# A change to a kernel

A Trainium2 kernel in raw Bass. Each change is traced through the code before it is run; then its result is given, and at the end why.

## The inputs

From the reference program:

~~~python
D_MODEL = 1024
BATCH = 1
SEQ = 1024
DEPTH = 1
DEC_BATCH = 8
DEC_SEQ = 8
PAST_LEN = 8192
PAGE_SIZE = 128
DN_HEADS = 8
DN_HD = 128
DN_DIM = DN_HEADS * DN_HD
QKV_DIM = 3 * DN_DIM
CONV_W = 4
DN_CHUNK = 64
POOL_WINDOWS = (2, 4, 8, 16)
POOL_GROUPS = 4
POOL_DIM = D_MODEL
POOL_GD = POOL_DIM // POOL_GROUPS
POOL_MAX = 16
MEM_LEN = 256
CA_HEADS = 4
CA_HD = D_MODEL // CA_HEADS
MOE_GROUPS = 8
MOE_EPG = 8
MOE_EXPERTS = MOE_GROUPS * MOE_EPG
MOE_TOPK = 2
MOE_FF = D_MODEL // 4
MOE_BLOCK = 128
N_IN = QKV_DIM + DN_DIM + 2 * DN_HEADS + POOL_DIM + 2 * D_MODEL
LN_EPS = 1e-5
NORM_EPS = 1e-6
kernel_name = "hybrid_deltanet_pool_hmoe_decoder_step"
~~~

The reference program's inputs, by name, type and shape:

~~~text
x_prompt: float32 [1, 1024, 1024]
x_sample: float32 [8, 8, 1024]
cache_mem_k: float32 [1, 8, 256, 4, 256]
cache_mem_v: float32 [1, 8, 256, 4, 256]
state_delta: float32 [1, 8, 8, 128, 128]
state_conv: float32 [1, 8, 3, 3072]
state_pool: float32 [1, 8, 15, 1024]
mem_prompt: float32 [1, 256, 1024]
w_in: float32 [1, 1024, 7184]
w_conv: float32 [1, 4, 3072]
a_log: float32 [1, 8]
dt_bias: float32 [1, 8]
w_onorm: float32 [1, 128]
w_pool: float32 [1, 4, 256, 256]
pool_scale: float32 [1, 1024]
w_out: float32 [1, 1024, 1024]
ln1_g: float32 [1, 1024]
ln1_b: float32 [1, 1024]
w_cq: float32 [1, 1024, 1024]
w_ck: float32 [1, 1024, 1024]
w_cv: float32 [1, 1024, 1024]
w_co: float32 [1, 1024, 1024]
ln2_g: float32 [1, 1024]
ln2_b: float32 [1, 1024]
w_router_group: float32 [1, 1024, 8]
w_router_expert: float32 [1, 1024, 64]
w_gate: float32 [1, 64, 1024, 256]
w_up: float32 [1, 64, 1024, 256]
w_down: float32 [1, 64, 256, 1024]
ln3_g: float32 [1, 1024]
ln3_b: float32 [1, 1024]
~~~

## The kernel

This version passes the check below. Parts that the changes do not touch are left out, as marked.

~~~python
from contextlib import ExitStack
import numpy as np
import concourse.bass as bass
from concourse import mybir
ALU = mybir.AluOpType
ACT = mybir.ActivationFunctionType
F32 = mybir.dt.float32
BF16 = mybir.dt.bfloat16
I32 = mybir.dt.int32
U32 = mybir.dt.uint32
AX_X = mybir.AxisListType.X
P = 128
D = 1024
KC = D // P
SEQ, NB, DS = 1024, 8, 8
NS = NB * DS
T = SEQ + NS
NT = SEQ // P + 1
H, HD = 8, 128
QKV = 3 * H * HD
CW = 4
POOLW = (2, 4, 8, 16)
PG = 256
PM = 16
MEM = 256
CAH, CAD = 4, 256
EG, EPG, E, FF = 8, 8, 64, 256
O_Z = QKV
O_A = O_Z + H * HD
O_P = O_A + 2 * H
O_GA = O_P + D
O_GB = O_GA + D
ALPHA = 2.0 ** 0.25
LN_EPS = 1e-5
NORM_EPS = 1e-6
LEVELS = 7
SLEVELS = 3
SEGS = ((0, 512), (512, 512), (1024, 64))
BLK = 64
# ... lines 40 to 47 stand in the diff
    return P if t < NT - 1 else NS
def constants():
    i = np.arange(P)
    level = np.zeros((P, LEVELS, P), np.float32)
    for n in range(LEVELS):
        s = 1 << n
        same = (i[:, None] // (2 * s)) == (i[None, :] // (2 * s))
        level[:, n] = same & ((i[:, None] // s) % 2 == 1) & ((i[None, :] // s) % 2 == 0)
    block8 = (i[:, None] // DS == i[None, :] // DS).astype(np.float32)
    upper = (i[:, None] <= i[None, :]).astype(np.float32)
    ident = np.eye(P, dtype=np.float32)
    ones = np.ones((P, P), np.float32)
    inseq = (i[:, None] // DS == np.arange(NB)[None, :]).astype(np.float32)
    early = np.ones((P, len(POOLW), PM), np.float32)
    for g, w in enumerate(POOLW):
        for t in range(w):
            early[:, g, t] = w / (t + 1)
    eps = np.tile(np.array([NORM_EPS, NORM_EPS * HD, LN_EPS, 1.0], np.float32), (P, 1))
    parts = [eps, ident, upper, ones, upper * block8, block8, inseq, early.reshape(P, -1), level.reshape(P, -1)]
    return np.concatenate(parts, axis=1)
C_EPS = 0
C_ID, C_UP, C_ONE, C_UP8, C_BLK8 = (4 + n * P for n in range(5))
C_SEQ = 4 + 5 * P
C_EARLY = C_SEQ + NB
# ... lines 72 to 77 left out
def routing_constants():
# ... lines 79 to 82 left out
    parts = [strict, row * np.arange(EG), row * np.arange(E), valid, row * np.arange(NMAX) * BLK,
             row * np.arange(NBLK // RND) * RND, i[:, None]]
    return np.concatenate([p.astype(np.float32) for p in parts], axis=1)
NMAX = -(-T // BLK)
# ... lines 87 to 90 left out
RC_ROUND = RC_START + NMAX
RC_PART = RC_ROUND + NBLK // RND
# ... lines 93 to 95 left out
def phase_a(nc, A, O, M):
    with ExitStack() as ctx:
        def sb(name, shape, dt=F32):
            return ctx.enter_context(nc.sbuf_tensor(name, shape, dt))
        def sem(name):
            return ctx.enter_context(nc.semaphore(name))
# ... lines 102 to 210 left out
        def _(pe):
# ... lines 212 to 273 left out
            for g in range(4):
                base = U_POOL + g * PER_G
                def project(w, first):
                    for c in range(2):
                        for s, (at, n) in enumerate(SEGS):
                            b = begin(first + 3 * c + s)
                            for k in range(KC):
                                mm = nc.tensor.matmul(b[:, 0:n], w[:, k, c * P:(c + 1) * P], M.xT[:, k, at:at + n],
# ... lines 282 to 296 left out
                for c in range(2):
                    for s, (at, n) in enumerate(SEGS):
                        b = begin(base + 13 + 3 * c + s)
                        for k in range(2):
                            mm = nc.tensor.matmul(b[:, 0:n], wpool[:, k, c * P:(c + 1) * P], pooled[:, k, at:at + n],
# ... lines 302 to 304 left out
        def _(act):
# ... lines 306 to 308 left out
            for t in range(NT + 2):
                n = nrow(t)
                for half in range(2):
# ... lines 312 to 317 left out
                    nc.scalar.copy(dst, v).then_inc(unit_out, 1)
            b = leave(U_PAR)
            nc.scalar.copy(M.par[:, :], b[:, 0:R_ALL]).then_inc(unit_out, 1)
            for half in range(2):
                b = leave(U_SC + half)
                n = (CW - 1) * NB
                nc.scalar.copy(M.stateT[:, 12 * half:12 * half + 12, :], b[:, 0:12 * n].rearrange("p (c n) -> p c n", n=n)
                               ).then_inc(unit_out, 1)
            for half in range(2):
                b = leave(U_SP + half)
                n = (PM - 1) * NB
                nc.scalar.copy(statep[:, 4 * half:4 * half + 4, :], b[:, 0:4 * n].rearrange("p (c n) -> p c n", n=n)
# ... lines 330 to 333 left out
            nc.scalar.copy(ab[:, 0:NT - 1, :], b[:, 0:np_].rearrange("p (t n) -> p t n", n=2 * H))
            nc.scalar.copy(ab[0:NS, NT - 1, :], b[0:NS, np_:np_ + 2 * H]).then_inc(unit_out, 1)
# ... lines 336 to 345 left out
            nc.scalar.copy(M.scal[:, :, S_GC:S_GC + 8], b[:, 0:np_].rearrange("p (t h) -> p h t", h=H))
            nc.scalar.copy(M.scal[0:NS, :, S_GC + 8], b[0:NS, 128:128 + H])
            nc.scalar.copy(gl[:, 0:NT - 1, :], b[:, 64:64 + np_].rearrange("p (t h) -> p t h", h=H))
            nc.scalar.activation(M.scal[:, :, S_EGLS:S_EGLS + 8], b[:, 192:256].rearrange("p (b h) -> p h b", h=H), ACT.Exp)
            nc.scalar.activation(M.scal[:, :, S_EGL:S_EGL + 8], b[:, 64:64 + np_].rearrange("p (t h) -> p h t", h=H), ACT.Exp)
            nc.scalar.copy(gl[0:NS, NT - 1, :], b[0:NS, 136:136 + H]).then_inc(unit_out, 1)
# ... lines 352 to 354 left out
            for i in range(4):
                if i >= 2:
                    act.wait_ge(kv_out[i % 2], 16)
                for half in range(2):
                    b = leave(U_KV + 2 * i + half)
                    nc.scalar.copy(kvrow[:, i % 2, half * 512:(half + 1) * 512], b[:, :]).then_inc(unit_out, 1)
# ... lines 361 to 364 left out
            for g in range(4):
# ... lines 366 to 368 left out
                for c in range(2):
                    for s, (at, n) in enumerate(SEGS):
                        b = leave(base + 3 * c + s)
                        if at < SEQ:
                            nc.scalar.copy(praw[:, c, PM - 1 + at:PM - 1 + at + n], b[:, 0:n]).then_inc(unit_out, 1)
                        else:
                            nc.scalar.copy(psam[:, c, :, PM - 1:], b[:, 0:n].rearrange("p (b l) -> p b l", b=NB)
                                           ).then_inc(unit_out, 1)
                b = leave(base + 6)
                nc.scalar.copy(ptok[:, g * PG:(g + 1) * PG], b[0:NS, 0:PG])
                nc.scalar.copy(ptail[:, g * PG:(g + 1) * PG], b[0:PM - 1, PG:2 * PG]).then_inc(unit_out, 1)
                if g:
                    act.wait_ge(merged_ready, g)
                for c in range(2):
                    for s, (at, n) in enumerate(SEGS):
                        b = leave(base + 7 + 3 * c + s)
                        nc.scalar.activation(gate[:, c, at:at + n], b[:, 0:n], ACT.Tanh, scale=0.5).then_inc(unit_out, 1)
                act.wait_ge(dve_step, DVE_ALL + 1)
                for c in range(2):
                    for s, (at, n) in enumerate(SEGS):
                        b = leave(base + 13 + 3 * c + s)
                        nc.scalar.activation(M.mT[:, 2 * g + c, at:at + n], b[:, 0:n], ACT.Copy,
# ... lines 391 to 398 left out
        def _(dve):
            link_sem = ctx.enter_context(nc.semaphore("a_link"))
            link_n = [0]
            def link(ins):
                link_n[0] += 1
                ins.then_inc(link_sem, 1)
                dve.wait_ge(link_sem, link_n[0])
# ... lines 406 to 408 left out
            link(v.tensor_tensor(u[:, :, :], ab[:, :, 0:H], dtb[:, :].unsqueeze(1).to_broadcast((P, NT, H)), ALU.add))
# ... lines 410 to 412 left out
            link(v.tensor_tensor(u[:, :, :], u[:, :, :], u2[:, :, :], ALU.add))
# ... lines 414 to 419 left out
            link(v.tensor_scalar(M.scal[:, :, S_BETA:S_BETA + 9], ab[:, :, H:2 * H].rearrange("p t h -> p h t"),
                                 0.5, 0.5, ALU.mult, ALU.add))
# ... lines 422 to 431 left out
            link(v.tensor_scalar(M.par[:, R_ON:R_ALL], M.par[:, R_ON:R_ALL], 0.25 * float(HD) ** 0.5, None, ALU.mult))
            for g in range(4):
# ... lines 434 to 443 left out
                for lev in range(g + 1):
                    d = 1 << lev
                    lo = 2 * d - 1
                    for c in range(2):
# ... lines 448 to 451 left out
                        v.tensor_tensor(dc[:, lo:], a[:, c, lo:PM - 1 + SEQ], a[:, c, lo - d:PM - 1 + SEQ - d], ALU.add)
                    sd = pw_as if lev % 2 == 0 else pw_bs
                    link(v.tensor_tensor(sd[:, :, :, lo:], s[:, :, :, lo:], s[:, :, :, lo - d:PM - 1 + DS - d], ALU.add))
# ... lines 455 to 465 left out
                for c in range(2):
                    last = v.scalar_tensor_tensor(pooled[:, c, SEQ:T].rearrange("p (b l) -> p b l", b=NB), pw_as[:, c, :, PM - 1:],
                                                  1.0 / w, psam[:, c, :, PM - 1:], ALU.mult, ALU.subtract)
                last.then_inc(pooled_ready, 1)
                dve.wait_ge(pooled_ready, g + 1)
                dve.wait_ge(unit_out, base + PER_G)
                v.scalar_tensor_tensor(M.mT[:, 2 * g:2 * g + 2, :], gate[:, :, :], 1.0, M.mT[:, 2 * g:2 * g + 2, :],
                                       ALU.add, ALU.mult).then_inc(merged_ready, 1)
            dve.wait_ge(merged_ready, 4)
GROUPS = (("0", 4, LEVELS), ("1", 4, LEVELS), ("s", 1, SLEVELS))
def steps_b():
    pe, dv, ac, pl = [], [], [], []
    dv += ["head", "pack", "conv1", "conv0", "silu1", "silu0", "conv2", "silu2", "nk", "nq"]
    ac += ["cst", "tanh1", "tanh0", "sqk", "sqq", "tanh2", "rk", "rq"]
    for g, c, levels in GROUPS:
        pe += ["T" + g, "M" + g]
        dv += ["row" + g, "dec" + g, "A" + g, "PT" + g]
        ac += ["eA" + g, "eT" + g, "eR" + g]
        pl += ["tri" + g, "eB" + g, "eM" + g, "qg" + g]
        for n in range(levels):
            pe += [f"Z{g}{n}"] + ([f"W{g}{n}"] if n else [])
            dv += [f"X{g}{n}"]
            ac += [f"Z{g}{n}"] if n else []
            pl += [f"off{g}{n}"]
        pe += ["w" + g]
        ac += ["w" + g]
        if g == "s":
            pe += ["us", "vs", "vt", "os", "kvs"]
            ac += ["ut", "vn"]
            dv += ["vnT", "vexp", "oTs", "Ss"]
            pl += ["sdec"]
        else:
            for i in range(c):
                pe += [f"v{g}{i}", f"kv{g}{i}", f"o{g}{i}"]
                ac += [f"v{g}{i}"]
                dv += [f"S{g}{i}"]
            ac += ["o" + g]
    ac += ["tz", "tga", "sqo", "ro"]
    dv += ["z", "final"]
    return pe, dv, ac, pl
class Steps:
# ... lines 507 to 513 left out
    def last(self, h, name):
        return h * self.per_head + (self.start - self.per_head + self.names.index(name) + 1)
# ... lines 516 to 523 left out
def fill_steps(n, done, steps, budget):
    budget[0] += n
    count = 0
    while done + count < steps and budget[0] > 0:
        budget[0] -= SEGS[(done + count) // KC % len(SEGS)][1] / 512
        count += 1
    return count
def phase_b(nc, A, O, M):
    with ExitStack() as ctx:
        def sb(name, shape, dt=F32):
            return ctx.enter_context(nc.sbuf_tensor(name, shape, dt))
        def sem(name):
            return ctx.enter_context(nc.semaphore(name))
# ... lines 537 to 569 left out
        pe_s, dv_s, ac_s, pl_s = sem("pe_step"), sem("dve_step_b"), sem("act_step_b"), sem("pool_step")
# ... lines 571 to 575 left out
        PE, DV, AC, PL = (Steps(x, len(x)) for x in steps_b())
# ... lines 577 to 582 left out
        def _(sp):
# ... lines 584 to 588 left out
            def body(h, zload, load):
# ... lines 590 to 596 left out
                def load_w(f):
                    done = {3: 3, 4: 12, 0: 15, 1: 18, 2: 21}[f]
                    ahead = 1 if f > 2 else 2
                    if zload if f > 2 else load:
                        sp.wait_ge(unit_ready, h * U_PER + (U_FIRST + done))
# ... lines 602 to 609 left out
                rows = M.y_rows[bass.ds(h * FILL_ROWS + MIN_SLOTS, FILL_ROWS), :].rearrange("(c p) d -> p c d", p=FILL_P)
# ... lines 611 to 614 left out
            for out, n in ((conv_out, 32), (dp_out, 16), (ds_out, 16)):
                sp.sem_inc(out, n)
            with sp.Fori(0, H - 2) as h:
# ... lines 618 to 625 left out
        def _(pe):
            mm = nc.tensor.matmul
            tr = nc.tensor.transpose
            pe.sem_inc(pe_s, PE.start)
            def proj_step(j, f, i, base, pos):
                s, k = divmod(i, KC)
                at, n = SEGS[s]
# ... lines 633 to 639 left out
                m = mm(ring[pos % 2][:, 0:n], win[:, f, k, :], M.xT[:, k, at:at + n], start=(k == 0), stop=(k == KC - 1))
# ... lines 641 to 645 left out
            def body(h, more):
# ... lines 647 to 680 left out
                for g, nch, levels in GROUPS:
                    smp = g == "s"
                    n = NS if smp else P
                    at = [SEQ] if smp else [(4 * int(g) + c) * P for c in range(4)]
# ... lines 685 to 691 left out
                    for c in range(nch):
                        tr(b2[:, c * P:(c + 1) * P], cur[:, 1:3, :].rearrange("p j t -> p (j t)")[:, at[c]:at[c] + P], M.ident)
                    for c in range(nch):
                        m = tr(b3[0:n, c * P:(c + 1) * P], cur[:, 2, at[c]:at[c] + n], M.ident)
# ... lines 696 to 699 left out
                    for c in range(nch):
                        mm(b4[0:n, c * P:c * P + n], cur[:, 1, at[c]:at[c] + n], cur[:, 1, at[c]:at[c] + n], start=True, stop=True)
                        mm(b5[0:n, c * P:c * P + n], cur[:, 1, at[c]:at[c] + n], cur[:, 0, at[c]:at[c] + n], start=True, stop=True)
# ... lines 703 to 773 left out
                for at, n in SEGS:
                    mm(ring_bank()[:, 0:n], M.ones, tmp[:, 0, at:at + n], start=True, stop=True).then_inc(unit_ready, 1)
            with pe.Fori(0, H - 1) as h:
# ... lines 777 to 779 left out
        def _(act):
            a = nc.scalar
            act.sem_inc(ac_s, AC.start)
            def proj_out(f, s, base, pos):
                at, n = SEGS[s]
                act.wait_ge(unit_ready, base + (pos + 1))
                b = ring[pos % 2]
                if f < 3 and s < 2:
                    dst, src = raw[:, f, CW - 1 + at:CW - 1 + at + n], b[:, 0:n]
                elif f < 3:
                    dst, src = raws[:, f, :, CW - 1:], b[:, 0:n].rearrange("p (b l) -> p b l", b=NB)
                else:
                    dst, src = (zraw, garaw)[f - 3][:, at:at + n], b[:, 0:n]
                a.copy(dst, src).then_inc(unit_out, 1)
# ... lines 794 to 796 left out
            def body(h, more):
# ... lines 798 to 802 left out
                def fill(n):
                    for _ in range(fill_steps(n, nxt[0], steps, budget)):
                        nxt[0] += 1
                        if nxt[0] % KC == 0:
                            unit = nxt[0] // KC - 1
                            f = BODY[unit // 3][0]
                            if unit % 3 == 0:
                                if f == 3:
                                    act.wait_ge(dv_s, DV.last(h, "z"))
                                elif f == 4:
                                    act.wait_ge(ac_s, AC.last(h, "tga"))
# ... lines 814 to 825 left out
                a.copy(cst[:, :, :], b[0:27, 0:3 * P].rearrange("p (j n) -> p j n", j=3)).then_inc(unit_out, 1)
# ... lines 827 to 837 left out
                a.activation(tmp[:, 1, :], cur[:, 0, :], ACT.Square, scale=float(HD) ** 0.5).then_inc(ac_s, 1)
# ... lines 839 to 851 left out
                for g, nch, levels in GROUPS:
# ... lines 853 to 863 left out
                    for lev in range(levels):
# ... lines 865 to 868 left out
                        a.copy(Zs[0:n, 0:nch, 0:n], grid(b2)).then_inc(ac_s, 1)
# ... lines 870 to 878 left out
                    for c in range(4):
                        act.wait_ge(pe_s, PE(h, f"v{g}{c}"))
                        a.copy(vnew[:, c % 2, :], b5[:, 0:P]).then_inc(ac_s, 1)
# ... lines 882 to 884 left out
                    a.copy(oT[:, int(g) * 512:int(g) * 512 + 512], b6[:, :]).then_inc(ac_s, 1)
                act.wait_ge(pe_s, PE(h, "us"))
                a.copy(ut[:, :], b3[:, 0:NS]).then_inc(ac_s, 1)
                fill(FILL["sv"])
                act.wait_ge(pe_s, PE(h, "vt"))
                a.copy(vnew[0:NS, 0, :], b2[0:NS, 0:P]).then_inc(ac_s, 1)
# ... lines 891 to 897 left out
                for at, n in SEGS:
                    a.activation(ssq[:, at:at + n], leave()[:, 0:n], ACT.Ln, bias=M.epshd).then_inc(unit_out, 1)
                act.wait_ge(unit_out, base + pos[0])
                a.activation(ssq[:, :], ssq[:, :], ACT.Exp, scale=-0.5).then_inc(ac_s, 1)
            with act.Fori(0, H - 1) as h:
# ... lines 903 to 905 left out
        def _(pool):
            g_ = nc.gpsimd
            pool.sem_inc(pl_s, PL.start)
            g_.memset(vnT[:, :], 0.0).then_inc(pre, 1)
            g_.memset(raw[:, :, 0:CW - 1], 0.0).then_inc(pre, 1)
            def body(h):
                for g, nch, levels in GROUPS:
# ... lines 913 to 935 left out
                    for lev in range(levels):
# ... lines 937 to 942 left out
                        g_.tensor_tensor(off[0:n, lev % 2, 0:nch, 0:n], Am[0:n, 0:nch, 0:n], cols(M.level[:, lev, :]),
# ... lines 944 to 947 left out
            with pool.Fori(0, H) as h:
                body(h)
        @block.vector
        def _(dve):
            v = nc.vector
            dve.sem_inc(dv_s, DV.start)
            def body(h):
                n_link = [0]
                def link(ins):
                    n_link[0] += 1
                    ins.then_inc(link_s, 1)
                    dve.wait_ge(link_s, n_link[0])
# ... lines 960 to 972 left out
                def conv(j):
# ... lines 974 to 976 left out
                    for i in range(1, CW):
                        v.scalar_tensor_tensor(cur[:, j, 0:SEQ], raw[:, j, i:i + SEQ], wch[:, i, j:j + 1],
                                               cur[:, j, 0:SEQ], ALU.mult, ALU.add)
                        ins = v.scalar_tensor_tensor(cs, raws[:, j, :, i:i + DS], wch[:, i, j:j + 1], cs, ALU.mult, ALU.add)
# ... lines 981 to 983 left out
                def silu(j, tanh):
                    dve.wait_ge(ac_s, AC(h, f"tanh{j}"))
                    v.scalar_tensor_tensor(cur[:, j, :], tanh, 1.0, cur[:, j, :], ALU.add, ALU.mult).then_inc(dv_s, 1)
# ... lines 987 to 996 left out
                for g, nch, levels in GROUPS:
# ... lines 998 to 1031 left out
                    for c in range(4):
# ... lines 1033 to 1037 left out
                        v.scalar_tensor_tensor(S[:, (cc + 1) % 2, :], S[:, cc % 2, :], sch[:, S_EGL + cc:S_EGL + cc + 1],
                                               b3[:, 0:P], ALU.mult, ALU.add).then_inc(dv_s, 1)
# ... lines 1040 to 1043 left out
                v.tensor_tensor(vnT[:, 0:NS].rearrange("p (b l) -> p b l", b=NB), sv[:, :, 0:DS],
                                ut.rearrange("p (b l) -> p b l", b=NB), ALU.add).then_inc(dv_s, 1)
# ... lines 1046 to 1049 left out
                v.tensor_tensor(oT[:, SEQ:T], b6[:, 0:NS], qS[:, :], ALU.add).then_inc(dv_s, 1)
                dve.wait_ge(pe_s, PE(h, "kvs"))
                dve.wait_ge(pl_s, PL(h, "sdec"))
                v.tensor_tensor(Sb[:, 0:4, :], Sb[:, 0:4, :], b3[:, :].rearrange("p (b n) -> p b n", n=P), ALU.add)
                v.tensor_tensor(Sb[:, 4:8, :], Sb[:, 4:8, :], b7[:, :].rearrange("p (b n) -> p b n", n=P), ALU.add).then_inc(dv_s, 1)
                dve.wait_ge(ac_s, AC(h, "tz"))
                v.scalar_tensor_tensor(zc[:, :], zc[:, :], 1.0, zraw[:, :], ALU.add, ALU.mult).then_inc(dv_s, 1)
# ... lines 1057 to 1060 left out
                link(v.scalar_tensor_tensor(oT[:, :], gc[:, :], 1.0, oT[:, :], ALU.add, ALU.mult))
                v.tensor_tensor(M.mT[:, h, :], M.mT[:, h, :], oT[:, :], ALU.add).then_inc(dv_s, 1)
                dve.wait_ge(dv_s, DV(h, "final"))
            with dve.Fori(0, H - 1) as h:
# ... lines 1065 to 1070 left out
def steps_c():
    pe, dv, ac, pl = [], [], [], []
    for t in range(NT):
        pe += [f"y{t}"]
        dv += [f"r{t}", f"v{t}", f"n{t}"]
        ac += [f"s{t}"]
        pl += [f"x{t}"]
        if t:
            pe += [f"t{t - 1}"]
            ac += [f"t{t - 1}"]
    pe += [f"t{NT - 1}", "kt"]
    ac += [f"t{NT - 1}", "kt"]
    for u in range(KC * len(SEGS)):
        pe += [f"q{u}"]
        ac += [f"q{u}"]
    pl += ["qpad"]
    for t in range(NT - 1):
        pe += [f"S{t}"]
        dv += [f"m{t}"]
        ac += [f"e{t}"]
        dv += [f"p{t}"]
        if t:
            pe += [f"Y{t - 1}"]
            dv += [f"R{t - 1}", f"V{t - 1}", f"N{t - 1}"]
            ac += [f"s_{t - 1}"]
            pl += [f"X{t - 1}"]
        if t > 1:
            pe += [f"T{t - 2}"]
            ac += [f"T{t - 2}"]
            pe += [f"G{t - 2}"]
            ac += [f"G{t - 2}"]
        pe += [f"P{t}", f"O{t}"]
        ac += [f"P{t}", f"O{t}"]
    t = NT - 1
    pe += [f"Y{t - 1}"]
    dv += [f"R{t - 1}", f"V{t - 1}", f"N{t - 1}"]
    ac += [f"s_{t - 1}"]
    pl += [f"X{t - 1}"]
    for b in range(NB):
        pe += [f"K{b}", f"s{b}", f"p{b}", f"o{b}"]
        ac += [f"K{b}", f"e_{b}", f"p{b}", f"o{b}"]
        dv += [f"m_{b}", f"p_{b}"]
    for i in (t - 2, t - 1):
        pe += [f"T{i}", f"G{i}"]
        ac += [f"T{i}", f"G{i}"]
    pe += [f"Y{t}"]
    dv += [f"R{t}", f"V{t}", f"N{t}"]
    ac += [f"s_{t}"]
    pl += [f"X{t}"]
    pe += [f"T{t}", f"G{t}"]
    ac += [f"T{t}", f"G{t}"]
    return pe, dv, ac, pl
def phase_c(nc, A, O, M):
    with ExitStack() as ctx:
        def sb(name, shape, dt=F32):
            return ctx.enter_context(nc.sbuf_tensor(name, shape, dt))
        def sem(name):
            return ctx.enter_context(nc.semaphore(name))
# ... lines 1129 to 1154 left out
        pe_s, dv_s, ac_s, pl_s = sem("c_pe"), sem("c_dve"), sem("c_act"), sem("c_pool")
        link_s, alink_s, plink_s = sem("c_link"), sem("c_alink"), sem("c_plink")
        st = [Steps(x) for x in steps_c()]
        PE, DV, AC, PL = ((lambda name, s=s: s(0, name)) for s in st)
# ... lines 1159 to 1217 left out
        def _(pe):
# ... lines 1219 to 1254 left out
            for c in range(KC):
                for s, (at, n) in enumerate(SEGS):
# ... lines 1257 to 1261 left out
                    for k in range(KC):
                        m = mm(bank[6 + u % 2][:, 0:n], w1[:, k, c * P:(c + 1) * P], M.xT[:, k, at:at + n],
# ... lines 1264 to 1274 left out
            def route(t, last):
                pe.wait_ge(pl_s, PL(f"X{t}"))
                pe.wait_ge(ac_s, last)
# ... lines 1278 to 1350 left out
        def _(act):
            a = nc.scalar
            n_link = [0]
            def link(ins):
                n_link[0] += 1
                ins.then_inc(alink_s, 1)
                act.wait_ge(alink_s, n_link[0])
# ... lines 1358 to 1362 left out
            def rows_T(t, name, before):
                n = rows_of(t)
                act.wait_ge(pe_s, PE(name))
                for half in range(2):
                    ins = a.copy(M.xT[:, 4 * half:4 * half + 4, t * P:t * P + n],
# ... lines 1368 to 1375 left out
            for i in range(4):
                ins = a.copy(kT[:, 2 * i:2 * i + 2, :], bank[4 + i][:, :].rearrange("p (c n) -> p c n", n=MEM))
            ins.then_inc(ac_s, 1)
            for c in range(KC):
                for s, (at, n) in enumerate(SEGS):
                    u = 3 * c + s
                    act.wait_ge(pe_s, PE(f"q{u}"))
                    dst = qT[:, c, at:at + n] if at < SEQ else qs[:, c, 0:n]
                    a.copy(dst, bank[6 + u % 2][:, 0:n]).then_inc(ac_s, 1)
            def route(t):
# ... lines 1386 to 1388 left out
                a.copy(M.logits[0:n, t, :], bank[6][0:n, 0:EG + E]).then_inc(ac_s, 1)
            scale = float(CAD) ** -0.5
            for t in range(NT - 1):
# ... lines 1392 to 1401 left out
                for k in range(2):
                    ins = a.copy(prT[:, k, :, :], bank[4 + k][:, :].rearrange("p (h n) -> p h n", n=P))
                ins.then_inc(ac_s, 1)
                act.wait_ge(pe_s, PE(f"O{t}"))
                for k in range(2):
                    ins = a.copy(oTt[:, 4 * k:4 * k + 4, :], bank[6 + k][:, :].rearrange("p (h n) -> p h n", n=P))
                ins.then_inc(ac_s, 1)
            rstd(NT - 2, f"V{NT - 2}")
            for b in range(NB):
                act.wait_ge(pe_s, PE(f"K{b}"))
                for i in range(4):
                    ins = a.copy(kT[:, 2 * i:2 * i + 2, :], bank[4 + i][:, :].rearrange("p (c n) -> p c n", n=MEM))
# ... lines 1414 to 1418 left out
                a.copy(prT[:, :, 0, :], bank[5][:, 0:2 * P].rearrange("p (k n) -> p k n", n=P)).then_inc(ac_s, 1)
                act.wait_ge(pe_s, PE(f"o{b}"))
                a.copy(oTt[:, :, b * DS:(b + 1) * DS], bank[6][:, 0:KC * DS].rearrange("p (c l) -> p c l", l=DS)).then_inc(ac_s, 1)
# ... lines 1422 to 1427 left out
        def _(pool):
            g_ = nc.gpsimd
            n_link = [0]
            def link(ins):
                n_link[0] += 1
                ins.then_inc(plink_s, 1)
                pool.wait_ge(plink_s, n_link[0])
            def affine(t, i, name, tname):
# ... lines 1436 to 1442 left out
                g_.tensor_tensor(xo[0:n, i % 2, :], xo[0:n, i % 2, :], lnb[0:n, :], ALU.add).then_inc(pl_s, 1)
# ... lines 1444 to 1451 left out
        def _(dve):
            v = nc.vector
            n_link = [0]
            def link(ins):
                n_link[0] += 1
                ins.then_inc(link_s, 1)
                dve.wait_ge(link_s, n_link[0])
            def norm(t, i, y, s, freed):
# ... lines 1460 to 1465 left out
                for half in range(2):
                    ins = v.scalar_tensor_tensor(ri[:, half * 512:half * 512 + 512], xrow[0:n, i % 2, half * 512:half * 512 + 512],
                                                 ALPHA, bank[2 * (i % 2) + half][0:n, :], ALU.mult, ALU.add)
# ... lines 1469 to 1477 left out
            def soft(maxes, banks, heads, e):
# ... lines 1479 to 1482 left out
                v.tensor_scalar(mx[:, 1, 0:heads], mx[:, 0, 0:heads], -float(CAD) ** -0.5, None, ALU.mult).then_inc(dv_s, 1)
# ... lines 1484 to 1499 left out
def phase_r(nc, A, O, M):
    with ExitStack() as ctx:
        def sb(name, shape, dt=F32):
            return ctx.enter_context(nc.sbuf_tensor(name, shape, dt))
        def sem(name):
            return ctx.enter_context(nc.semaphore(name))
        bank = [ctx.enter_context(nc.psum_tensor(f"r_bank{i}", [P, 512], F32)) for i in range(4)]
        rc = sb("rc", [P, RC_ALL])
        strict = rc[:, RC_STRICT:RC_STRICT + P]
        iota8 = rc[:, RC_I8:RC_I8 + EG]
        iota64 = rc[:, RC_I64:RC_I64 + E]
        valid = rc[:, RC_VALID:RC_VALID + NT]
        starts = rc[:, RC_START:RC_START + NMAX]
        rounds = rc[:, RC_ROUND:RC_ROUND + NBLK // RND]
        part = rc[:, RC_PART:RC_PART + 1]
        tok = sb("tok", [P, NT], I32)
        g3 = [sb(f"g3_{i}", [P, NT, EG]) for i in range(2)]
        e3 = [sb(f"e3_{i}", [P, NT, E]) for i in range(2)]
        em = sb("em", [P, NT, E])
        oh = sb("oh", [P, 2, NT, E])
        before = sb("before", [P, NT, E])
        both = sb("both", [P, NT, E])
        s1 = [sb(f"s1_{i}", [P, NT]) for i in range(8)]
        cnt = sb("cnt", [P, E])
        big = sb("big", [P, E, NMAX])
        nb = sb("nb", [P, E])
        bend = sb("bend", [P, E])
        base = sb("base", [P, E])
        one = sb("one", [P, E])
        destf = sb("destf", [P, 2, NT])
        bexp = sb("bexp", [P, 1])
# ... lines 1531 to 1537 stand in the diff
        table_zero, scat, rows_in, tab_out = sem("table_zero"), sem("scattered"), sem("rows_in"), sem("tab_out")
        link_s = sem("r_link")
        to_act, from_act, to_pe, from_pe, dest_ready, tab_ready = (sem(n) for n in
            ("to_act", "from_act", "to_pe", "from_pe", "dest_ready", "tab_ready"))
        block = ctx.enter_context(nc.Block())
        @block.sync
        def _(sp):
            sp.dma_start(rc[:, :], A["rconst"]).then_inc(rc_in, 16)
            sp.dma_start(tok[:, :], A["tokens"]).then_inc(tok_in, 16)
            sp.wait_ge(zeroed, 1)
            sp.dma_start(M.row_tok.rearrange("(p n) o -> p (n o)", p=BLK), zero[:, :]).then_inc(table_zero, 16)
            sp.wait_ge(tab_ready, 1)
# ... lines 1550 to 1556 stand in the diff
            nc.gpsimd.memset(zero[:, :], 0).then_inc(zeroed, 1)
            pool.wait_ge(table_zero, 16)
            pool.wait_ge(tok_in, 16)
            pool.wait_ge(dest_ready, 1)
            for t in range(NT):
                for i in range(2):
                    n = rows_of(t)
                    nc.gpsimd.indirect_dma_start(
                        out=M.row_tok, out_offset=bass.IndirectOffsetOnAxis(ap=M.dest[0:n, i, t:t + 1], axis=0),
                        in_=tok[0:n, t:t + 1], in_offset=None).then_inc(scat, 16)
        @block.scalar
        def _(act):
            act.wait_ge(to_act, 1)
            nc.scalar.activation(g3[0][:, :, :], g3[0][:, :, :], ACT.Exp).then_inc(from_act, 1)
            act.wait_ge(to_act, 2)
            nc.scalar.activation(s1[4][:, :], s1[4][:, :], ACT.Exp).then_inc(from_act, 1)
        @block.tensor
        def _(pe):
            mm = nc.tensor.matmul
            pe.wait_ge(to_pe, 1)
            flat = both[:, :, :].rearrange("p t e -> p (t e)")
            bef = before[:, :, :].rearrange("p t e -> p (t e)")
            for b, (at, n) in enumerate(((0, 512), (512, E))):
                mm(bank[b][:, 0:n], strict, flat[:, at:at + n], start=True, stop=False)
                mm(bank[b][:, 0:n], M.ones, bef[:, at:at + n], start=False, stop=True)
# ... lines 1582 to 1584 left out
            nc.tensor.transpose(bank[3][0:BLK, 0:NBLK], rowsf[:, :], M.ident[0:NBLK, 0:NBLK]).then_inc(from_pe, 1)
        @block.vector
        def _(dve):
            v = nc.vector
            n_link = [0]
            def link(ins):
                n_link[0] += 1
                ins.then_inc(link_s, 1)
                dve.wait_ge(link_s, n_link[0])
            def wide(a, m):
                return a.unsqueeze(2).to_broadcast((P, NT, m))
            def first_hot(out, x, best, iota, m, scratch, idx):
                over = iota.unsqueeze(1).to_broadcast((P, NT, m))
                link(v.tensor_tensor(scratch, x, wide(best, m), ALU.is_equal))
                link(v.scalar_tensor_tensor(scratch, scratch, -float(m), over, ALU.mult, ALU.add))
                link(v.tensor_reduce(idx, scratch, AX_X, ALU.min))
                link(v.tensor_scalar(idx, idx, float(m), None, ALU.add))
# ... lines 1602 to 1611 left out
            link(v.tensor_scalar(g3[1][:, :, :], g3[1][:, :, :], -1.0, FAR, ALU.add, ALU.mult))
            link(v.tensor_copy(e3[0][:, :, :].rearrange("p t (g e) -> p t g e", g=EG),
                               g3[1][:, :, :].unsqueeze(3).to_broadcast((P, NT, EG, EPG))))
            link(v.tensor_tensor(em[:, :, :], el, e3[0][:, :, :], ALU.add))
            link(v.tensor_reduce(s1[2][:, :], em[:, :, :], AX_X, ALU.max))
            first_hot(oh[:, 0], em[:, :, :], s1[2][:, :], iota64, E, e3[1][:, :, :], s1[1][:, :])
            link(v.scalar_tensor_tensor(em[:, :, :], oh[:, 0], -2.0 * FAR, em[:, :, :], ALU.mult, ALU.add))
            link(v.tensor_reduce(s1[3][:, :], em[:, :, :], AX_X, ALU.max))
            first_hot(oh[:, 1], em[:, :, :], s1[3][:, :], iota64, E, e3[1][:, :, :], s1[1][:, :])
            v.tensor_tensor(s1[4][:, :], s1[3][:, :], s1[2][:, :], ALU.subtract).then_inc(to_act, 1)
            link(v.tensor_tensor(both[:, :, :], oh[:, 0], oh[:, 1], ALU.add))
            link(v.tensor_tensor(both[:, :, :], both[:, :, :], wide(valid, E), ALU.mult))
            link(v.memset(before[:, 0, :], 0.0))
            for t in range(1, NT):
                link(v.tensor_tensor(before[:, t, :], before[:, t - 1, :], both[:, t - 1, :], ALU.add))
            v.tensor_copy(s1[7][:, 0:1], part).then_inc(to_pe, 1)
            dve.wait_ge(from_act, 1)
            link(v.tensor_reduce(s1[5][:, :], g3[0][:, :, :], AX_X, ALU.add))
            dve.wait_ge(from_act, 2)
            link(v.scalar_tensor_tensor(s1[6][:, :], s1[4][:, :], 1.0, s1[5][:, :], ALU.add, ALU.mult))
            link(v.reciprocal(M.w12[:, 0, :], s1[6][:, :]))
            link(v.tensor_tensor(M.w12[:, 1, :], s1[4][:, :], M.w12[:, 0, :], ALU.mult))
            dve.wait_ge(from_pe, 1)
            link(v.tensor_copy(cnt[:, :], bank[2][:, 0:E]))
            link(v.tensor_tensor(big[:, :, :], cnt[:, :].unsqueeze(2).to_broadcast((P, E, NMAX)),
                                 starts.unsqueeze(1).to_broadcast((P, E, NMAX)), ALU.is_gt))
# ... lines 1638 to 1644 stand in the diff
            for i in range(2):
                link(v.tensor_tensor(e3[i][:, :, :], em[:, :, :], oh[:, i], ALU.mult))
                link(v.tensor_reduce(destf[:, i, :], e3[i][:, :, :], AX_X, ALU.add))
            v.tensor_copy(M.dest[:, :, :], destf[:, :, :]).then_inc(dest_ready, 1)
            link(v.tensor_scalar(e3[0][:, 0, :], bend[:, :], part, None, ALU.is_le))
            link(v.tensor_reduce(bexp[:, :], e3[0][:, 0, :], AX_X, ALU.add))
            link(v.tensor_scalar(bexp[:, :], bexp[:, :], float(E - 1), None, ALU.min))
            link(v.tensor_copy(bexpi[:, :], bexp[:, :]))
            link(v.tensor_scalar(npf[:, :], rounds, bend[:, E - 1:E], None, ALU.is_lt))
            link(v.tensor_reduce(bexp[:, :], npf[:, :], AX_X, ALU.add))
            v.tensor_copy(npi[:, :], bexp[:, :]).then_inc(tab_ready, 1)
            dve.wait_ge(rows_in, 16)
# ... lines 1657 to 1670 stand in the diff
            return ctx.enter_context(nc.sbuf_tensor(name, shape, dt))
        def sem(name):
            return ctx.enter_context(nc.semaphore(name))
        bT = ctx.enter_context(nc.psum_tensor("d_t", [P, 512], F32))
        bH = ctx.enter_context(nc.psum_tensor("d_h", [P, 512], F32))
        bY = [ctx.enter_context(nc.psum_tensor(f"d_y{i}", [P, 2, 512], F32)) for i in range(RND)]
        wg = sb("wg_e", [P, RND, KC, FF])
        wu = sb("wu_e", [P, RND, KC, FF])
        wd = sb("wd_e", [P, RND, 2, D])
        idx = sb("idx", [BLK, RND], I32)
        xg = sb("xg", [BLK, RND, D])
        xT = sb("xT_e", [P, RND, KC, BLK])
        th = sb("th", [P, RND, 2, BLK])
        hh = sb("hh", [P, RND, 2, BLK])
        yb = sb("yb", [BLK, RND, D])
        wg_in, wu_in, wd_in, xg_in, idx_set, y_out = ([sem(f"{n}{j}") for j in range(RND)] for n in
# ... lines 1687 to 1692 stand in the diff
            return eng.value_load(M.blk_d[NBLK:NBLK + 1, 0:1], min_val=1, max_val=most)
        def chunks(b, n):
            return b.rearrange("p (c n) -> p c n", n=n)
        block = ctx.enter_context(nc.Block())
        @block.sync
        def _(sp):
            with sp.Fori(0, rounds(sp)) as i:
                es = [sp.value_load(M.blk_d[bass.ds(RND * i + j, 1), 0:1], min_val=0, max_val=E - 1) for j in range(RND)]
                for j in range(RND):
                    e = es[j]
# ... lines 1703 to 1709 stand in the diff
            with pool.Fori(0, rounds(pool)) as i:
                for j in range(RND):
                    pool.sem_clear(idx_set[j])
                    pool.wait_ge(pe_s, PE.last(i, f"T{j}"))
                    nc.gpsimd.tensor_copy(idx[:, j:j + 1], M.idx_all[:, bass.ds(RND * i + j, 1)]).then_inc(idx_set[j], 1)
                    pool.wait_ge(idx_set[j], 1)
                    nc.gpsimd.indirect_dma_start(out=xg[:, j, :], out_offset=None, in_=M.x2d,
                                                 in_offset=bass.IndirectOffsetOnAxis(ap=idx[:, j:j + 1], axis=0)
                                                 ).then_inc(xg_in[j], 16)
        @block.tensor
        def _(pe):
            mm, tr = nc.tensor.matmul, nc.tensor.transpose
            pe.sem_inc(pe_s, PE.start)
            def turn(i, j):
                pe.wait_ge(ac_s, AC(i, f"x{j - 1}") if j else AC.last(i, f"x{RND - 1}"))
                pe.wait_ge(xg_in[j], (i + 1) * 16)
                rows = xg[:, j, :].rearrange("n (p k) -> n k p", k=KC)
                mm(bT[:, 0:BLK], rows[:, 0, :], M.ident[0:BLK, 0:BLK], start=True, stop=True)
                for k in range(1, KC):
                    m = tr(bT[:, k * BLK:(k + 1) * BLK], rows[:, k, :], M.ident[0:BLK, 0:BLK])
                m.then_inc(pe_s, 1)
            def hidden(i, j):
                pe.wait_ge(ac_s, AC(i, f"x{j}"))
                pe.wait_ge(dv_s, DV(i, f"h{j - 1}") if j else DV.last(i, f"h{RND - 1}"))
                for a, (w, w_in) in enumerate(((wg, wg_in), (wu, wu_in))):
                    pe.wait_ge(w_in[j], (i + 1) * 16)
                    wv = w[:, j].rearrange("p k (f c) -> p k c f", c=2)
                    for c in range(2):
                        for k in range(KC):
# ... lines 1739 to 1761 stand in the diff
            act.sem_inc(ac_s, AC.start)
            for j in range(RND):
                act.sem_inc(y_out[j], 16)
            def x(i, j):
                act.wait_ge(pe_s, PE(i, f"T{j}"))
                a.copy(xT[:, j], chunks(bT[:, :], BLK)).then_inc(ac_s, 1)
# ... lines 1768 to 1811 stand in the diff
            return ctx.enter_context(nc.sbuf_tensor(name, shape, dt))
        def sem(name):
            return ctx.enter_context(nc.semaphore(name))
        RB = 3
        lng, lnb = sb("lng_e", [P, D]), sb("lnb_e", [P, D])
        x2 = sb("x2", [P, RB, D])
        ys = sb("ys", [P, RB, 2, D])
        ro = sb("ro", [P, RB, D])
        stats = sb("stats_e", [P, 2, 6])
        mv = sb("mv_e", [P, RB, 2])
        rs = sb("rs_e", [P, RB, 4])
        ln_in = sem("e_ln_in")
        x2_in = [sem(f"e_x2_in{i}") for i in range(RB)]
        ys_in = [sem(f"e_ys_in{i}") for i in range(RB)]
        out = [sem(f"e_out{i}") for i in range(RB)]
        scaled, summed, counted, normed, gained, shifted = (sem("e_" + n) for n in
            ("scaled", "summed", "counted", "normed", "gained", "shifted"))
        link_s, alink_s = sem("e_link"), sem("e_alink")
        def dst(t):
            return O["y_prompt"][0, t * P:(t + 1) * P, :] if t < NT - 1 else O["y_sample"].rearrange("b l d -> (b l) d")
        block = ctx.enter_context(nc.Block())
        @block.sync
        def _(sp):
# ... lines 1835 to 1848 left out
        def _(pool):
            def gather(t):
# ... lines 1851 to 1853 left out
                for i in range(2):
                    nc.gpsimd.indirect_dma_start(out=ys[0:n, t % RB, i, :], out_offset=None, in_=M.y_rows,
                                                 in_offset=bass.IndirectOffsetOnAxis(ap=M.dest[0:n, i, t:t + 1], axis=0)
# ... lines 1857 to 1860 left out
            for t in range(NT):
# ... lines 1862 to 1865 left out
                nc.gpsimd.tensor_tensor(ro[0:n, t % RB, :], ro[0:n, t % RB, :], lnb[0:n, :], ALU.add).then_inc(shifted, 1)
# ... lines 1867 to 1870 left out
            def link(ins):
                n_link[0] += 1
                ins.then_inc(alink_s, 1)
                act.wait_ge(alink_s, n_link[0])
# ... lines 1875 to 1894 left out
        def _(dve):
            v = nc.vector
            n_link = [0]
            def link(ins):
                n_link[0] += 1
                ins.then_inc(link_s, 1)
                dve.wait_ge(link_s, n_link[0])
# ... lines 1902 to 1908 left out
            for t in range(NT):
# ... lines 1910 to 1913 left out
                link(v.scalar_tensor_tensor(x, ys[0:n, i, 0, :], M.w12[0:n, 0, t:t + 1], x, ALU.mult, ALU.add))
                v.scalar_tensor_tensor(x, ys[0:n, i, 1, :], M.w12[0:n, 1, t:t + 1], x, ALU.mult, ALU.add).then_inc(summed, 1)
# ... lines 1916 to 1920 left out
def build(nc, A, O):
    with ExitStack() as ctx:
        def sb(name, shape, dt=F32):
            return ctx.enter_context(nc.sbuf_tensor(name, shape, dt))
        M = Persistent()
        M.const = sb("const", [P, C_ALL])
        M.eps, M.epshd, M.lneps = (M.const[:, n:n + 1] for n in range(3))
        M.ident = M.const[:, C_ID:C_ID + P]
        M.upper = M.const[:, C_UP:C_UP + P]
        M.ones = M.const[:, C_ONE:C_ONE + P]
        M.upper8 = M.const[:, C_UP8:C_UP8 + P]
        M.block8 = M.const[:, C_BLK8:C_BLK8 + P]
        M.inseq = M.const[:, C_SEQ:C_SEQ + NB]
        M.early = M.const[:, C_EARLY:C_LEVEL].rearrange("p (g t) -> p g t", t=PM)
        M.level = M.const[:, C_LEVEL:C_ALL].rearrange("p (l n) -> p l n", n=P)
        M.xT = sb("xT", [P, KC, T])
        M.mT = sb("mT", [P, KC, T])
        M.y_rows = nc.dram_tensor("y_rows", (SLOTS, D), F32, kind="Internal").ap()
# ... lines 1939 to 1944 left out
        M.logits = sb("logits", [P, NT, EG + E])
        M.dest = sb("dest", [P, 2, NT], I32)
        M.w12 = sb("w12", [P, 2, NT])
        M.idx_all = sb("idx_all", [BLK, NBLK], I32)
        M.row_tok = nc.dram_tensor("row_tok", (SLOTS, 1), I32, kind="Internal").ap()
        M.blk_d = nc.dram_tensor("blk_d", (NBLK + 1, 1), I32, kind="Internal").ap()
        M.x1d = nc.dram_tensor("x1_rows", (T, D), F32, kind="Internal").ap()
        M.x2d = nc.dram_tensor("x2_rows", (T, D), F32, kind="Internal").ap()
# ... lines 1953 to 1964 left out
def kernel(**inputs):
# ... lines 1966 to 1978 left out
    A["tokens"] = nc.dram_tensor("in_tokens", (P, NT), I32, kind="ExternalInput").ap()
# ... lines 1980 to 1984 left out
~~~

## The check

Each version is built for the chip and then run in the instruction-level simulator with its race detector on. The run must end, and the outputs must be finite and agree with the reference within bounds. A version can fail by a data race, a semaphore race, a deadlock, NaN or inf, wrong values, a read of memory that it has not written, or a refusal by the build. The simulator fills memory that was never written with NaN and refuses most reads of bytes that still belong to an earlier tile.

## Change 1, to the kernel above

~~~diff
--- before.py
+++ after.py
@@ -40,8 +40,9 @@
 NBLK = (2 * T + E * (BLK - 1)) // BLK
 RND = 3
 NBLK = -(-NBLK // RND) * RND
-SLOTS = NBLK * BLK
-MIN_SLOTS = 2 * T
+LEAD = RND - 1
+SLOTS = (LEAD + NBLK) * BLK
+MIN_SLOTS = LEAD * BLK + 2 * T
 FILL_ROWS = (SLOTS - MIN_SLOTS) // H
 FILL_P = max(n for n in range(1, P + 1) if FILL_ROWS % n == 0)
 def rows_of(t):
@@ -1531,7 +1532,7 @@
         bexpi = sb("bexpi", [P, 1], I32)
         npf = sb("npf", [P, NBLK // RND])
         npi = sb("npi", [P, 1], I32)
-        zero = sb("zero", [BLK, NBLK], I32)
+        zero = sb("zero", [BLK, LEAD + NBLK], I32)
         rowsf = sb("rowsf", [NBLK, BLK])
         rowsi = sb("rowsi", [NBLK, BLK], I32)
         rc_in, tok_in, zeroed = sem("rc_in"), sem("tok_in"), sem("r_zeroed")
@@ -1550,7 +1551,7 @@
             sp.dma_start(M.blk_d[0:NBLK, :], bexpi[0:NBLK, :]).then_inc(tab_out, 16)
             sp.dma_start(M.blk_d[NBLK:NBLK + 1, :], npi[0:1, :]).then_inc(tab_out, 16)
             sp.wait_ge(scat, 16 * 2 * NT)
-            sp.dma_start(rowsi[:, :], M.row_tok.rearrange("(b n) o -> b (n o)", n=BLK)).then_inc(rows_in, 16)
+            sp.dma_start(rowsi[:, :], M.row_tok[LEAD * BLK:, :].rearrange("(b n) o -> b (n o)", n=BLK)).then_inc(rows_in, 16)
             sp.wait_ge(tab_out, 32)
         @block.gpsimd
         def _(pool):
@@ -1638,7 +1639,7 @@
             link(v.tensor_reduce(nb[:, :], big[:, :, :], AX_X, ALU.add))
             link(v.tensor_tensor_scan(bend[:, :], one[:, :], nb[:, :], 0.0, ALU.mult, ALU.add))
             link(v.tensor_tensor(base[:, :], bend[:, :], nb[:, :], ALU.subtract))
-            link(v.tensor_scalar(base[:, :], base[:, :], float(BLK), None, ALU.mult))
+            link(v.tensor_scalar(base[:, :], base[:, :], float(BLK), float(LEAD * BLK), ALU.mult, ALU.add))
             v.tensor_tensor(em[:, 0:8, :], bank[0][:, :].rearrange("p (t e) -> p t e", e=E),
                             base[:, :].unsqueeze(1).to_broadcast((P, 8, E)), ALU.add)
             link(v.tensor_tensor(em[:, 8, :], bank[1][:, 0:E], base[:, :], ALU.add))
@@ -1657,14 +1658,15 @@
             v.tensor_copy(rowsf[:, :], rowsi[:, :]).then_inc(to_pe, 1)
             dve.wait_ge(from_pe, 2)
             link(v.tensor_copy(M.idx_all[:, :], bank[3][0:BLK, 0:NBLK]))
+def due(j):
+    return (j + 1) % RND
 def steps_d():
     pe, dv, ac = [], [], []
     for j in range(RND):
-        pe += [f"T{j}"] + ([f"D{j - 1}"] if j else []) + [f"H{j}"]
-        ac += [f"x{j}"] + ([f"y{j - 1}"] if j else []) + [f"t{j}"]
-        dv += ([f"z{j - 1}"] if j else []) + [f"h{j}"]
-    last = RND - 1
-    return pe + [f"D{last}"], dv + [f"z{last}"], ac + [f"y{last}"]
+        pe += [f"T{j}", f"D{due(j)}", f"H{j}"]
+        ac += [f"x{j}", f"y{due(j)}", f"t{j}"]
+        dv += [f"z{due(j)}", f"h{j}"]
+    return pe, dv, ac
 def phase_d(nc, A, O, M):
     with ExitStack() as ctx:
         def sb(name, shape, dt=F32):
@@ -1687,6 +1689,7 @@
                                                       ("wg_in", "wu_in", "wd_in", "xg_in", "idx_set", "y_out"))
         pe_s, dv_s, ac_s = sem("d_pe"), sem("d_dve"), sem("d_act")
         link_s = sem("d_link")
+        cleared, pe_tail, tail = sem("d_cleared"), sem("d_pe_tail"), sem("d_tail")
         PE, DV, AC = (Steps(x, len(x)) for x in steps_d())
         most = NBLK // RND
         def rounds(eng):
@@ -1703,7 +1706,7 @@
                     sp.wait_ge(pe_s, PE.last(i, f"H{j}"))
                     sp.dma_start(wg[:, j], A["w_gate"][0, bass.ds(e, 1)].rearrange("e (p k) f -> p (e k) f", p=P)).then_inc(wg_in[j], 16)
                     sp.dma_start(wu[:, j], A["w_up"][0, bass.ds(e, 1)].rearrange("e (p k) f -> p (e k) f", p=P)).then_inc(wu_in[j], 16)
-                    sp.wait_ge(pe_s, PE.last(i, f"D{j}"))
+                    sp.wait_ge(pe_s, PE(i, f"D{j}") if j else PE.last(i, f"D{j}"))
                     sp.dma_start(wd[:, j], A["w_down"][0, bass.ds(e, 1)].rearrange("e (p c) d -> p (e c) d", p=P)).then_inc(wd_in[j], 16)
         @block.gpsimd
         def _(pool):
@@ -1739,23 +1742,27 @@
                             m = mm(bH[:, (2 * a + c) * BLK:(2 * a + c + 1) * BLK], wv[:, k, c, :], xT[:, j, k, :],
                                    start=(k == 0), stop=(k == KC - 1))
                 m.then_inc(pe_s, 1)
-            def down(i, j):
-                pe.wait_ge(wd_in[j], (i + 1) * 16)
-                pe.wait_ge(dv_s, DV(i, f"h{j}"))
-                pe.wait_ge(ac_s, AC.last(i, f"y{j}"))
-                pe.wait_ge(dv_s, DV.last(i, f"z{j}"))
+            def down(i, s, done):
+                pe.wait_ge(wd_in[s], (i + 1) * 16)
+                pe.wait_ge(dv_s, DV.last(i, f"h{s}") if s else DV(i, f"h{s}"))
+                pe.wait_ge(ac_s, AC.last(i, f"y{s}"))
+                pe.wait_ge(dv_s, DV.last(i, f"z{s}"))
                 for half in range(2):
                     for c in range(2):
-                        m = mm(bY[j][0:BLK, half, :], hh[:, j, c, :], wd[:, j, c, half * 512:(half + 1) * 512],
+                        m = mm(bY[s][0:BLK, half, :], hh[:, s, c, :], wd[:, s, c, half * 512:(half + 1) * 512],
                                start=(c == 0), stop=(c == 1))
-                m.then_inc(pe_s, 1)
-            with pe.Fori(0, rounds(pe)) as i:
+                m.then_inc(done, 1)
+            for s in range(1, RND):
+                pe.sem_inc(wd_in[s], 16)
+            pe.wait_ge(cleared, 2)
+            n = rounds(pe)
+            with pe.Fori(0, n) as i:
                 for j in range(RND):
                     turn(i, j)
-                    if j:
-                        down(i, j - 1)
+                    down(i, due(j), pe_s)
                     hidden(i, j)
-                down(i, RND - 1)
+            for s in range(1, RND):
+                down(n, s, pe_tail)
         @block.scalar
         def _(act):
             a = nc.scalar
@@ -1768,44 +1775,50 @@
             def t(i, j):
                 act.wait_ge(pe_s, PE(i, f"H{j}"))
                 a.activation(th[:, j], chunks(bH[:, 0:2 * BLK], BLK), ACT.Tanh, scale=0.5).then_inc(ac_s, 1)
-            def y(i, j):
-                act.wait_ge(pe_s, PE(i, f"D{j}"))
-                act.wait_ge(y_out[j], (i + 1) * 16)
-                a.copy(yb[:, j, 0:512], bY[j][0:BLK, 0, :]).then_inc(ac_s, 1)
-                act.wait_ge(ac_s, AC(i, f"y{j}"))
-                act.wait_ge(dv_s, DV(i, f"z{j}"))
-                act.dma_start(M.y_rows[bass.ds((RND * i + j) * BLK, BLK), :], yb[:, j, :]).then_inc(y_out[j], 16)
+            def y(i, s, ready, level, done, other):
+                act.wait_ge(ready, level)
+                act.wait_ge(y_out[s], (i + 1) * 16)
+                a.copy(yb[:, s, 0:512], bY[s][0:BLK, 0, :]).then_inc(*done)
+                for sem_, at in other:
+                    act.wait_ge(sem_, at)
+                at = RND * i + (s - 1) if s else RND * i + LEAD
+                act.dma_start(M.y_rows[bass.ds(at * BLK, BLK), :], yb[:, s, :]).then_inc(y_out[s], 16)
             n = rounds(act)
             with act.Fori(0, n) as i:
                 for j in range(RND):
+                    s = due(j)
                     x(i, j)
-                    if j:
-                        y(i, j - 1)
+                    y(i, s, pe_s, PE(i, f"D{s}"), (ac_s, 1), ((ac_s, AC(i, f"y{s}")), (dv_s, DV(i, f"z{s}"))))
                     t(i, j)
-                y(i, RND - 1)
+            for s in range(1, RND):
+                y(n, s, pe_tail, s, (tail, 1), ((tail, 2 * s),))
             for j in range(RND):
-                act.wait_ge(y_out[j], n * 16 + 16)
+                act.wait_ge(y_out[j], n * 16 + (32 if j else 16))
                 a.copy(th[0:1, j, 0, 0:1], th[0:1, j, 0, 1:2])
         @block.vector
         def _(dve):
             v = nc.vector
             dve.sem_inc(dv_s, DV.start)
-            def z(i, j):
-                dve.wait_ge(pe_s, PE(i, f"D{j}"))
-                dve.wait_ge(y_out[j], (i + 1) * 16)
-                v.tensor_copy(yb[:, j, 512:], bY[j][0:BLK, 1, :]).then_inc(dv_s, 1)
-            with dve.Fori(0, rounds(dve)) as i:
+            v.memset(hh[:, 1:, :, :], 0.0).then_inc(cleared, 1)
+            v.memset(wd[:, 1:, :, :], 0.0).then_inc(cleared, 1)
+            def z(i, s):
+                dve.wait_ge(y_out[s], (i + 1) * 16)
+                return v.tensor_copy(yb[:, s, 512:], bY[s][0:BLK, 1, :])
+            n = rounds(dve)
+            with dve.Fori(0, n) as i:
                 dve.sem_clear(link_s)
                 for j in range(RND):
-                    if j:
-                        z(i, j - 1)
+                    dve.wait_ge(pe_s, PE(i, f"D{due(j)}"))
+                    z(i, due(j)).then_inc(dv_s, 1)
                     dve.wait_ge(ac_s, AC(i, f"t{j}"))
                     v.scalar_tensor_tensor(th[:, j], th[:, j], 1.0, chunks(bH[:, 0:2 * BLK], BLK),
                                            ALU.add, ALU.mult).then_inc(link_s, 1)
                     dve.wait_ge(link_s, j + 1)
                     v.scalar_tensor_tensor(hh[:, j], th[:, j], 0.5, chunks(bH[:, 2 * BLK:4 * BLK], BLK),
                                            ALU.mult, ALU.mult).then_inc(dv_s, 1)
-                z(i, RND - 1)
+            for s in range(1, RND):
+                dve.wait_ge(pe_tail, s)
+                z(n, s).then_inc(tail, 1)
 def phase_e(nc, A, O, M):
     with ExitStack() as ctx:
         def sb(name, shape, dt=F32):
~~~

### Trace

1. Hunks in order.
 - Constants: `LEAD = 2`; `SLOTS` and `MIN_SLOTS` move up by 128 rows.
 - Phase R: `zero` is widened, the `row_tok` read skips 128 rows, and `base` gains 128.
 - `steps_d`: slots 1 and 2 go down one round late.
 - New semaphores: `cleared`, `pe_tail`, `tail`.
 - SP: the wait before the `wd` load changes.
 - PE: `down` takes a slot and a target semaphore, `wd_in[1..2]` are preset, and a tail is added.
 - ACT: `y` gets new row numbers and a tail, and the final `y_out` levels change.
 - DVE: two memsets, a reordered `z`, and a tail.

2. Sizes. 2T = 2176 and E*63 = 4032, so (6208)//64 = 97, rounded up to NBLK = 99. SLOTS = 101*64 = 6464 and MIN_SLOTS = 2304. FILL_ROWS = 4160/8 = 520, the same as before ((6336-2176)/8), so FILL_P stays 104. The fill for h = 7 ends at 2304 + 4160 = 6464, exactly the tensor's end.

3. Are rows 0..2303 of `y_rows` all written by phase D? At least 34 blocks hold rows, so there are at least 12 rounds, and 3*12 + 2 = 38 blocks are written against the 36 blocks of MIN_SLOTS. Covered.

4. Token table. `zero` is [64, 101], and `row_tok` viewed with p = 64 gives n = 101, which matches. The read of rows 128..6463 is 6336 = 99*64 rows, filling `rowsi` [99, 64]. `base` becomes (bend-nb)*64 + 128, exact in fp32. `bexp` comes from `bend`, not `base`, so expert numbers are unshifted. `M.dest` carries the shift both to the scatter and to phase E's gather. Consistent.

5. Output rows. In round i, slot 0 holds block 3i and writes block row 3i+2. Slot 1 holds block 3(i-1)+1 and needs 2+3i-2 = 3i; the code gives `RND * i + (s - 1)` = 3i. Slot 2 needs 3i+1 and gets it. Tail with i = n at its largest, 33: slot 2 writes block 100, rows 6400..6463, inside 6464. Round 0 writes blocks 0 and 1 from cleared data, which no token names.

6. Step lists. PE: T0 D1 H0 T1 D2 H1 T2 D0 H2. ACT: x0 y1 t0 x1 y2 t1 x2 y0 t2. DVE: z1 h0 z2 h1 z0 h2. The three loops issue exactly these orders. `Steps` is partly left out; from its printed `last`, round 0 gives index+1, which the initial `sem_inc` of `start` (the list length) covers.

7. Can SP and PE block each other? SP round 0 loads wg0, wu0, wd0, then wg1, wu1, then waits for `PE(0, "D1")`. D1 follows T0 and needs `wd_in[1] >= 16`, preset by PE, and `cleared >= 2`. It completes. For slot 2, D2 comes after H0 and T1, whose inputs are loaded by then. H1 needs wg1, which was issued earlier. D0 needs wd0, also loaded. No cycle.

8. Could the preset of `wd_in[1]` mix with a DMA's increments? The first DMA into wd[1] is issued only after D1 of round 0, hence after the preset and its wait for 16. D1 of round 1 waits 32, and the next DMA waits for that D1. At the tail the wait is (n+1)*16, equal to 16 + 16n from n loads. One load is in flight at a time, so this closes.

9. Are `hh` and `wd` initialised and protected? The DVE memsets of slots 1..2 increment `cleared` to 2, and PE waits 2; only both together reach it. The SP overwrite of wd[1] is behind D1. The DVE write of hh[1] in round i waits t1, which waits H1, which follows D1 on PE; matmuls complete in program order (the Trainium skill, TensorE page). `down(i, 1)` waits `DV.last(i, "h1")`, the h1 of round i-1, which is the right data. `down(i, 0)` waits h0 of the same round.

10. bY and yb in the loop. Before D of slot s, PE waits the previous y and z of that slot. ACT and DVE each wait `y_out[s] >= (i+1)*16` before rewriting yb. The DMA waits both its own y step and the DVE's z step on separate semaphores. Closed. Final levels: slot 0 ends at 16+16n, slots 1 and 2 at 32+16n, matching the last waits.

11. The tail, by hand. PE: down(n,1) makes `pe_tail` 1, down(n,2) makes it 2. Down(n,2) waits only wd_in[2], h2, y2 and z2 of round n-1; nothing there waits for the tail copies of slot 1.
 - ACT, s = 1: waits pe_tail 1, copies yb[1, 0:512], adds 1 to `tail`, waits `tail >= 2`, issues the DMA of yb[1].
 - DVE, s = 1: waits pe_tail 1, copies yb[1, 512:], adds 1. DVE, s = 2: waits `pe_tail >= 2` and `y_out[2] >= (n+1)*16`, copies yb[2, 512:], adds 1.

12. Which increments can meet `tail >= 2`? The intended pair is ACT's copy and DVE's z for slot 1. Does anything hold DVE's slot 2 copy until ACT's slot 1 copy is done? pe_tail 2 comes from PE, unheld by `tail`; y_out[2] at (n+1)*16 comes from the DMA of round n-1. Neither depends on ACT's tail copy. So DVE's two increments alone can bring `tail` to 2.

13. In that order ACT passes its wait while its own copy of yb[1, 0:512] may still run, and the DMA reads that half. The ACT queue's order does not help: the DMA is launched by the sequencer, and the PSUM page says the sequencer only waits for earlier engine instructions to be dispatched, not completed. The in-loop form avoided this by waiting `ac_s` and `dv_s` separately. The wait for 4 at s = 2 needs all four increments and is sound.

14. `pe_tail` is raised by PE alone and waited at 1 and 2, so it has one source. `y_out[1]` in the tail is raised by one DMA at a time. The three new semaphores are small against the 256 on the core, of which some are reserved.

15. Weighing: indexing, sizes, initial contents and loop waits hold. What remains is `tail`, shared by two engines with an intermediate wait at 2 that two different pairs of increments can satisfy. The missing order also exposes yb[1] to an unordered read, but the cause is met at the semaphore wait itself. Whether ACT's copy happens to finish first in time does not supply the order, so the race detector is expected to report a semaphore race.

Verdict before the run: it fails with a semaphore race (chance of passing: 6 in 100).

### Result

The version failed with a semaphore race.

~~~text
SemaphoreRace: DVE (I-7383) increments semaphore 196:d_tail from 3 to 4 and is not ordered after Activation (I-7831)'s wait for it >= 2, which can be met by Activation (I-7277) (incremented it to 1) and also by this update: on hardware the wait may pass after either.
~~~

## Trying a fix

Step 12 found it: the DVE's 3-to-4 increment (I-7383) is its slot 2 `z`, unordered with Activation's wait I-7831, the `tail >= 2` at `s = 1`; I-7277 is the slot 1 copy. Each engine needs its own counter, as in the loop.

~~~diff
--- before.py
+++ after.py
@@ -1690,5 +1690,5 @@
         pe_s, dv_s, ac_s = sem("d_pe"), sem("d_dve"), sem("d_act")
         link_s = sem("d_link")
-        cleared, pe_tail, tail = sem("d_cleared"), sem("d_pe_tail"), sem("d_tail")
+        cleared, pe_tail, tail, z_tail = sem("d_cleared"), sem("d_pe_tail"), sem("d_tail"), sem("d_z_tail")
         PE, DV, AC = (Steps(x, len(x)) for x in steps_d())
         most = NBLK // RND
@@ -1792,5 +1792,5 @@
                     t(i, j)
             for s in range(1, RND):
-                y(n, s, pe_tail, s, (tail, 1), ((tail, 2 * s),))
+                y(n, s, pe_tail, s, (tail, 1), ((tail, s), (z_tail, s)))
             for j in range(RND):
                 act.wait_ge(y_out[j], n * 16 + (32 if j else 16))
@@ -1819,5 +1819,5 @@
             for s in range(1, RND):
                 dve.wait_ge(pe_tail, s)
-                z(n, s).then_inc(tail, 1)
+                z(n, s).then_inc(z_tail, 1)
 def phase_e(nc, A, O, M):
     with ExitStack() as ctx:
~~~

`tail` now counts only ACT's copies and `z_tail` only the DVE's, so a later increment follows the counted one on the same engine. Each DMA waits for both halves of its slot of `yb`. One more semaphore is needed, a small count. The run had already reached the tail, so the loop looks sound; a fault in the last `y_out` waits or wrong values in phase E could still have been hidden. Chance of passing: 90 in 100.

The patched version passed the check.

The run confirms that separate counters remove the race and that phase D's drain gives right values; the version was not run on a chip. The patch cures the fault, at the price of one semaphore, with the late `down` kept. "Each engine needs its own counter" is too strong: holding DVE's slot 2 copy until `tail` has reached 2 would also order the increments.

## Why change 1 failed

An increment that a wait for at least a count did not count, and that could stand in for one that it counted, is safe only when it is ordered after the wait or after the increments that the wait counted. The rule comes from the check; the harm to a chip, a store of stale data from `yb[1]`, follows from the code and the PSUM page. Before the change every slot's copies ran inside the loop, and each store from `yb` waited for them on `ac_s` and `dv_s` separately.

The trace in hindsight. The verdict was right. Step 12 decided it, by asking what holds DVE's slot 2 increment back, and step 13 followed it to the DMA's unordered read; both hold. The recounts agree: 99 blocks, 6464 rows in `SLOTS`, 520 fill rows for each h, last block row 100, final `y_out` levels 16+16n and 32+16n. Step 6 rested partly on the left-out body of `Steps`. The patched version keeps the indexing, the presets, the memsets and the late `down`, and passed, which supports steps 2 to 10 in the simulator. That the DMA reads `yb[1]` early was not shown by a run; it is inferred from code and page.

To carry over. For each wait for at least a count, check whether every increment that it does not count is ordered after the wait or after the increments that it counts. Where two engines raise one semaphore, as in this drain, see whether one engine's next increment can stand in for the other's missing one.
